# A change to a kernel

A Trainium2 kernel in Tile. Each change is traced through the code before it is run; then its result is given, and at the end why.

## The inputs

From the reference program:

~~~python
D_MODEL = 1024
BATCH = 1
SEQ = 1024
DEPTH = 2
N_A = DEPTH // 2
N_B = DEPTH - N_A
HEAD_DIM = 64
MIX_WIDTH = D_MODEL
MEM_HEADS = 4
MEM_WIDTH = MEM_HEADS * HEAD_DIM
MEM_LEN = 256
CONV_CH = MIX_WIDTH - MEM_WIDTH
CONV_K = 3
NSA_HEADS = CONV_CH // HEAD_DIM
NSA_KV_GROUPS = 2
NSA_HPG = NSA_HEADS // NSA_KV_GROUPS
N_BRANCH = 3
NSA_Q_WIDTH = NSA_HEADS * HEAD_DIM
NSA_GATE_WIDTH = NSA_HEADS * N_BRANCH
CMP_LEN = 32
CMP_STRIDE = 16
CMP_HIDDEN = 256
SEL_BLOCK = 64
SEL_TOPK = 16
N_LOCAL_SEL = 2
WINDOW = 512
Q_BLOCK = 128
REL_BUCKETS = 32
REL_MAX_DIST = 1024
FF_DIM = 4 * D_MODEL
EPS = 1e-6
NEG = -1e30
FORCE_SCORE = 1e4
kernel_name = "yoco_shortconv_nsa_hybrid"
_drawn_inputs = setup_inputs
def setup_inputs(seed: int = 0) -> dict:
    key = jax.random.key(seed)
    ks = jax.random.split(key, 22)
    def nrm(k, shape, scale):
        return jax.random.normal(k, shape, jnp.float32) * scale
    def gain(k, shape):
        return 1.0 + 0.1 * jax.random.normal(k, shape, jnp.float32)
    a_in = 3 * CONV_CH + MEM_WIDTH
    b_in = NSA_Q_WIDTH + NSA_GATE_WIDTH + MEM_WIDTH
    return {
        "x": nrm(ks[0], (BATCH, SEQ, D_MODEL), 1.0),
        "mem": nrm(ks[1], (BATCH, MEM_LEN, D_MODEL), 1.0),
        "mix_norm": gain(ks[2], (DEPTH, D_MODEL)),
        "a_w_in": nrm(ks[3], (N_A, D_MODEL, a_in), D_MODEL ** -0.5),
        "a_conv_w": nrm(ks[4], (N_A, CONV_K, CONV_CH), CONV_K ** -0.5),
        "b_w_in": nrm(ks[5], (N_B, D_MODEL, b_in), D_MODEL ** -0.5),
        "b_q_gain": gain(ks[6], (N_B, HEAD_DIM)),
        "kv_norm": gain(ks[7], (D_MODEL,)),
        "w_kv_shared": nrm(ks[8], (D_MODEL, 6 * NSA_KV_GROUPS * HEAD_DIM), D_MODEL ** -0.5),
        "k_gain": gain(ks[9], (N_BRANCH, HEAD_DIM)),
        "cmp_pos": nrm(ks[10], (2, CMP_LEN, HEAD_DIM), 0.1),
        "cmp_w1": nrm(ks[11], (2, CMP_LEN * HEAD_DIM, CMP_HIDDEN), (CMP_LEN * HEAD_DIM) ** -0.5),
        "cmp_w2": nrm(ks[12], (2, CMP_HIDDEN, HEAD_DIM), CMP_HIDDEN ** -0.5),
        "rel_bias": nrm(ks[13], (REL_BUCKETS, NSA_HEADS), 0.5),
        "mem_norm": gain(ks[14], (D_MODEL,)),
        "mem_w_kv": nrm(ks[15], (DEPTH, D_MODEL, 2 * MEM_WIDTH), D_MODEL ** -0.5),
        "mem_q_gain": gain(ks[16], (DEPTH, HEAD_DIM)),
        "mem_k_gain": gain(ks[17], (DEPTH, HEAD_DIM)),
        "w_out": nrm(ks[18], (DEPTH, MIX_WIDTH, D_MODEL), MIX_WIDTH ** -0.5),
        "mlp_norm": gain(ks[19], (DEPTH, D_MODEL)),
        "w_up": nrm(ks[20], (DEPTH, D_MODEL, FF_DIM), D_MODEL ** -0.5),
        "w_down": nrm(ks[21], (DEPTH, FF_DIM, D_MODEL), FF_DIM ** -0.5),
    }
def setup_inputs(seed=0):
    import zlib
    import numpy as np
    out = dict(_drawn_inputs(seed))
    spreads = {}
    factors = {'b_q_gain': 8.0,
     'kv_norm': 3.485,
     'k_gain': 8.0,
     'cmp_pos': 3.876,
     'mem_norm': 7.456,
     'mem_q_gain': 8.0,
     'mem_k_gain': 8.0}
    for name, (base, spread) in spreads.items():
        noise = np.random.default_rng([zlib.crc32(name.encode()), seed]).standard_normal(out[name].shape)
        drawn = base * np.exp(spread * noise) if base else spread * noise
        out[name] = __import__('jax').numpy.asarray(drawn.astype(out[name].dtype))
    for name, factor in factors.items():
        out[name] = (out[name] * factor).astype(out[name].dtype)
    return out
~~~

## The kernel

This version passes the check below. Parts that the changes do not touch are left out, as marked.

~~~python
import math
from contextlib import ExitStack
import concourse.bass as bass
import concourse.tile as tile
from concourse import mybir
from concourse._compat import with_exitstack
F32 = mybir.dt.float32
F32R = mybir.dt.float32r
AF = mybir.ActivationFunctionType
OP = mybir.AluOpType
AX = mybir.AxisListType
S, D, FF = 1024, 1024, 4096
CH = 512
KT = D // 128
HD = 64
# ... lines 16 to 20 left out
NY = 127
XC = 16 * NY
WP = XA + XB
# ... lines 24 to 26 left out
C_MIXG, C_MLPG, C_KVG, C_MEMG = 0, 16, 32, 40
# ... lines 28 to 30 left out
NPRM = C_POS + 32
def f(ap):
    return ap.bitcast(F32)
@with_exitstack
def trunk(ctx: ExitStack, tc: tile.TileContext, a, out):
    nc = tc.nc
    consts = ctx.enter_context(tc.tile_pool(name="consts", bufs=1))
    sb = ctx.enter_context(tc.tile_pool(name="sb", bufs=1))
    psum = ctx.enter_context(tc.tile_pool(name="psum", bufs=1, space=bass.MemoryType.PSUM))
    dram = ctx.enter_context(tc.tile_pool(name="dram", bufs=1, space=bass.MemoryType.DRAM))
    V, ACT, POOL, PE, DMA, LD = nc.vector, nc.scalar, nc.gpsimd, nc.tensor, nc.sync, nc.gpsimd
    ident = consts.tile([128, 128], F32, name="ident")
    DMA.dma_start(ident, a["ident"])
    ind2 = consts.tile([128, 2], F32, name="ind2")
    DMA.dma_start(ind2, a["ind2"])
    ones = consts.tile([128, 1], F32, name="ones")
    V.memset(ones, 1.0)
    prm = consts.tile([128, NPRM], F32, name="prm")
# ... lines 49 to 51 left out
    qg = consts.tile([128, 1], F32, name="qg")
    V.tensor_scalar(qg, prm[:, C_BQG:C_BQG + 1], HD ** -0.5, None, op0=OP.mult)
    mqg = consts.tile([128, 2], F32, name="mqg")
    V.tensor_scalar(mqg, prm[:, C_MQG:C_MQG + 2], HD ** -0.5, None, op0=OP.mult)
    nkg = consts.tile([128, 2], F32, name="nkg")
    V.tensor_scalar(nkg, prm[:, C_KG:C_KG + 2], -1.0, None, op0=OP.mult)
    nkcg = consts.tile([128, 1], F32, name="nkcg")
    V.tensor_scalar(nkcg, prm[:, C_KCG:C_KCG + 1], -1.0, None, op0=OP.mult)
    nmkg = consts.tile([128, 2], F32, name="nmkg")
    V.tensor_scalar(nmkg, prm[:, C_MKG:C_MKG + 2], -1.0, None, op0=OP.mult)
    halo = consts.tile([128, 6, 2], F32, name="halo")
# ... lines 63 to 79 stand in the diff
    tcd = scratch("tcd", [128, 12, N_CSTRIP], F32)
    def tmp(name="tmp"):
        return sb.tile([128, CH], F32, name=name, tag="tmp", bufs=4)
    def bank(tag, bufs, name):
        return psum.tile([128, 512], F32, name=name, tag=tag, bufs=bufs)
# ... lines 85 to 90 left out
    def pv_bank(name="pv"):
        return bank("pv", 1, name)
    def split(src, H, L):
        ACT.activation(H, src, AF.Copy)
        V.tensor_tensor(L, src, f(H), op=OP.subtract)
    def three(ps, wH, wL, xH, xL, start, stop):
        PE.matmul(ps, wH, xH, start=start, stop=False)
        PE.matmul(ps, wH, xL, start=False, stop=False)
        PE.matmul(ps, wL, xH, start=False, stop=stop)
    units, dma_done, split_done = [], {}, {}
    def reg(ap):
        units.append(ap)
        return len(units) - 1
    def w_dma(n):
        if n < len(units) and n not in dma_done:
            t = sb.tile([128, 1024], F32, name="wraw", tag="wraw", bufs=2)
            DMA.dma_start(t, units[n])
            dma_done[n] = t
    def w_split(n):
        if n < len(units) and n not in split_done:
            w_dma(n)
            H = sb.tile([128, 1024], F32R, name="wH", tag="wH", bufs=2)
            L = sb.tile([128, 1024], F32R, name="wL", tag="wL", bufs=2)
# ... lines 114 to 121 left out
    def dense(n, hs, nk=KT, ntok=CH):
        H, L = w_get(n)
        Hv = H.rearrange("p (k c) -> p k c", c=128)
        Lv = L.rearrange("p (k c) -> p k c", c=128)
        ps = mm_bank()
        for k in range(nk):
            three(ps[:, :ntok], Hv[:, k], Lv[:, k], hs[k][0], hs[k][1], k == 0, k == nk - 1)
        return ps
    def token_r(sq, rhs, nv, scale, npart=128, ntok=CH):
        nt = ntok // 128
        ps = tr_bank("ss")
        for j in range(nt):
            PE.matmul(ps[:, nv * j:nv * (j + 1)], sq[:npart, 128 * j:128 * (j + 1)], rhs[:npart],
                      start=True, stop=True)
        ms = sb.tile([128, 8], F32, name="ms", tag="ms", bufs=3)
        V.tensor_scalar(ms[:, :nt * nv], ps[:, :nt * nv], scale, EPS, op0=OP.mult, op1=OP.add)
        r = sb.tile([128, 8], F32, name="r", tag="rr", bufs=3)
        POOL.tensor_tensor(r[:, :nt * nv], ms[:, :nt * nv], half[:, :nt * nv], op=OP.pow)
        return r
    def bcast_r(r, nv, ntok=CH):
        ps = tr_bank("rb")
        nt = ntok // 128
        if nv > 1:
            w = tmp("rw")
            V.tensor_copy(w[:, :ntok].rearrange("p (n d) -> p n d", d=128 // nv),
                          r[:, :nt * nv, None].to_broadcast([128, nt * nv, 128 // nv]))
        for j in range(nt):
# ... lines 149 to 195 stand in the diff
        DMA.dma_start(dst, f(vt))
    def bias_setup():
        rvs = sb.tile([12, 512], F32, name="rvs", tag="tmp", bufs=4)
        tab = consts.tile([33, 12], F32, name="tab")
        DMA.dma_start(tab, a["table"])
        for j in range(NRV // 512):
            oh = sb.tile([33, 512], F32, name="oh", tag="tmp", bufs=4)
            DMA.dma_start(oh, a["onehot"][:, 512 * j:512 * (j + 1)])
            ps = lg_bank("rv")
            PE.matmul(ps[:12, :], tab, oh, start=True, stop=True)
            rvs = sb.tile([12, 512], F32, name="rvs", tag="tmp", bufs=4)
            ACT.activation(rvs, ps[:12, :], AF.Copy)
            DMA.dma_start(rvd[:, 512 * j:512 * (j + 1)], rvs)
    def bias_skew(h):
        dst = skd[h][0:128 * (WP + 1)].rearrange("(p w) -> p w", w=WP + 1)[:, :WP]
        DMA.dma_start(dst, rvd[h:h + 1, :WP].to_broadcast([128, WP]))
    def bias_cmp():
        for i in range(8):
            src = rvd[:, WP:WP + XC].rearrange("h (b y) -> b h y", y=NY)
            DMA.dma_start(tcd[16 * i:16 * (i + 1)], src[:, :, 7 - i:7 - i + N_CSTRIP])
    def zero_fill():
        z = consts.tile([128, 128], F32, name="z")
# ... lines 218 to 263 stand in the diff
        split(ps[:np_, :n], H[:np_, :n], L[:np_, :n])
# ... lines 265 to 294 stand in the diff
            o = 128 * (2 * jp + j)
            PE.matmul(lg[:, 256 * j:256 * j + 256], q[:, hf, o:o + 128],
                      kH[:, 256 * h:256 * h + 256], start=True, stop=False)
            PE.matmul(lg[:, 256 * j:256 * j + 256], q[:, hf, o:o + 128],
                      kL[:, 256 * h:256 * h + 256], start=False, stop=True)
        st = sb.tile([128, 8], F32, name="st", tag="st", bufs=4)
        nm, l_, rl = st[:, 0:2], st[:, 2:4], st[:, 4:6]
        V.tensor_reduce(nm, lg.rearrange("p (j m) -> p j m", j=2), axis=AX.X, op=OP.min)
        p = sb.tile([128, 2, 256], F32, name="mp", tag="sw", bufs=2)
# ... lines 304 to 306 left out
        V.reciprocal(rl, l_)
        for j in range(2):
            V.tensor_scalar(p[:, j], p[:, j], rl[:, j:j + 1], None, op0=OP.mult)
        tr = tr_bank()
        for kt in range(2):
            for j in range(2):
                PE.transpose(tr[:, 256 * kt + 128 * j:256 * kt + 128 * j + 128],
                             p[:, j, 128 * kt:128 * kt + 128], ident)
        H, L = pt_split(tr, 128, 512)
        pv = pv_bank()
        for kt in range(2):
# ... lines 318 to 357 stand in the diff
        for hf in range(2):
            h = 2 * t + hf
            s = sb.tile([128, 1272], F32, name="T", tag="T", bufs=2)
            lo = 512 if c == 0 else 0
            rd = skd[h][0:128 * WP].rearrange("(p w) -> p w", w=WP)
            DMA.dma_start(s[:, lo:N_STRIP], rd[:, 127 + lo:127 + N_STRIP])
            if c == 1:
# ... lines 365 to 375 stand in the diff
        nw = 128 * (i + 1 - w0)
# ... lines 377 to 383 stand in the diff
            w = sb.tile([128, 640], F32, name="sw", tag="sw", bufs=2)
            ss.append(s)
            sw.append(w)
            T = ts[hf]
            lhs = q[:, hf, 128 * il:128 * il + 128]
            def logits(kh, kl, base, p0, p1):
                lg = lg_bank()
                PE.matmul(lg[:, :p1 - p0], lhs, kh[:, base + p0:base + p1], start=True, stop=False)
                PE.matmul(lg[:, :p1 - p0], lhs, kl[:, base + p0:base + p1], start=False, stop=True)
                return lg
            def biased(dst, lg, d0, d1, p0, bias, br, n):
                V.tensor_tensor_reduce(dst[:, d0:d1], lg[:, d0 - p0:d1 - p0], bias, 1.0,
                                       3e38 if n == 0 else nm[:, hf, br, n - 1:n],
# ... lines 397 to 409 left out
            for p0, p1 in pieces(max(nw, 256)):
                lg = logits(wH, wL, 128 * w0, p0, p1)
                d0, d1 = p0, min(p1, nw)
                if i >= 4 and p0 == 0:
                    biased(w, lg, 0, 128, 0, T[:, N_STRIP:N_STRIP + 128], 2, n)
                    n += 1
                    d0 = 128
                m = N_STRIP - nw
                biased(w, lg, d0, d1, p0, T[:, m + d0:m + d1], 2, n)
                n += 1
            n2 = n - 1
            ACT.activation(s[:, :nck], s[:, :nck], AF.Exp, bias=nm[:, hf, 0, 0:1], scale=-1.0,
                           accum_out=l_[:, hf, 0:1])
            ACT.activation(s[:, nck:nck + nk], s[:, nck:nck + nk], AF.Exp,
# ... lines 424 to 429 stand in the diff
            for hf in range(2):
                V.tensor_scalar(rl[:, 3 * hf:3 * hf + 1], rl[:, 3 * hf:3 * hf + 1],
                                prm[:, C_VALID:C_VALID + 1], None, op0=OP.mult)
        for hf in range(2):
            for x, x0, x1, br in ((ss[hf], 0, nck, 0), (ss[hf], nck, nck + nk, 1), (sw[hf], 0, nw, 2)):
                V.tensor_scalar(x[:, x0:x1], x[:, x0:x1], rl[:, 3 * hf + br:3 * hf + br + 1], None,
                                op0=OP.mult)
        keys = [(ss, nck + 128 * j, vs[:, j, :]) for j in range(i + 1)]
        keys += [(sw, 128 * j, vw[:, w0 + j, :]) for j in range(nw // 128)]
        pv = pv_bank()
        first = True
        for b0 in range(0, len(keys), 2):
            ks = keys[b0:b0 + 2]
            tr = tr_bank()
            for j, (x, o, _) in enumerate(ks):
                for hf in range(2):
                    PE.transpose(tr[:, 256 * j + 128 * hf:256 * j + 128 * hf + 128],
                                 x[hf][:, o:o + 128], ident)
            H, L = pt_split(tr, 128, 256 * len(ks))
            for j, (_, _, v) in enumerate(ks):
                for x in (H, L):
                    PE.matmul(pv[:, :256], v, x[:, 256 * j:256 * j + 256], start=first, stop=False)
                    first = False
        tr = tr_bank()
        for hf in range(2):
            PE.transpose(tr[:nck, 128 * hf:128 * hf + 128], ss[hf][:, 0:nck], ident)
# ... lines 456 to 479 stand in the diff
        g = tmp("gc")
        ACT.activation(g, ps, AF.Copy)
        conv_sb["c"] = g
    def a_u(c, t, n):
        ps = dense(n, Hs["a", c])
        v = sb.tile([128, CH + 2], F32, name="cv", tag="cv", bufs=1)
        V.tensor_copy(v[:, 0:2], halo[:, t, :])
        V.tensor_tensor(v[:, 2:], ps, conv_sb["c"], op=OP.mult)
        V.tensor_copy(halo[:, t, :], v[:, CH:CH + 2])
        w = prm[:, C_CONV + 3 * t:C_CONV + 3 * t + 3]
        y = tmp("cy")
        ACT.activation(y, v[:, 2:], AF.Copy, scale=w[:, 2:3])
        V.scalar_tensor_tensor(y, v[:, 1:CH + 1], w[:, 1:2], y, op0=OP.mult, op1=OP.add)
        V.scalar_tensor_tensor(y, v[:, 0:CH], w[:, 0:1], y, op0=OP.mult, op1=OP.add)
        conv_sb["y"] = y
    def a_gate_b(c, t, n):
        ps = dense(n, Hs["a", c])
        y = conv_sb["y"]
        V.tensor_tensor(y, ps, y, op=OP.mult)
        H, L = q_tile()
        split(y, H, L)
# ... lines 501 to 512 stand in the diff
        V.tensor_tensor(X[c][t], ps, X[c][t], op=OP.add)
    As = {}
    def up_unit(key, j, n):
        ps = dense(n, Hs[key])
        r = tmp("relu")
        ACT.activation(r, ps, AF.Relu)
        V.tensor_tensor(r, r, r, op=OP.mult)
# ... lines 520 to 526 stand in the diff
            DMA.dma_start(last(t), X[c][t])
    def u_unit(kvi, c, n):
        ps = dense(n, Hs["kv", c])
        t = tmp("u")
        ACT.activation(t, ps, AF.Copy)
# ... lines 532 to 538 stand in the diff
            ps = mm_bank()
            for k in range(KT):
# ... lines 541 to 553 stand in the diff
        ACT.activation(z[:64], ps[:64], AF.Copy)
        tr = tr_bank("gt")
        for j in range(4):
            PE.transpose(tr[:, 36 * j:36 * j + 36], z[:36, 128 * j:128 * j + 128], ident[:36, :36])
        g = consts.tile([128, 4, 36], F32, name=f"gate{c}")
        gf = g.rearrange("p a b -> p (a b)")
        ACT.activation(gf, tr[:, :144], AF.Exp, scale=-1.0)
        V.tensor_scalar(gf, gf, 1.0, None, op0=OP.add)
        V.reciprocal(gf, gf)
        gates[c] = g
    FS = {}
    def cmp_start(kvi, c):
# ... lines 566 to 572 stand in the diff
        F = sb.tile([128, 16, 2, nb], F32, name="F", tag="wraw", bufs=2)
        for g in range(2):
            uv = U[:, g, :16 * (nb + 1)].rearrange("p (c k t) -> p k t c", k=8, t=2)
            for hi in range(2):
                o = F[:, 8 * hi:8 * hi + 8, g, :]
# ... lines 578 to 585 stand in the diff
        nr = 2 * (31 + c)
        FH, FL, ps = FS[kvi]
        H, L = (x.rearrange("p (k c) -> p k c", c=256) for x in w_get(n))
        for k in range(4):
            kk = 4 * j + k
            three(ps[:nr, :256], FH[:, kk], FL[:, kk], H[:, k], L[:, k], kk == 0, kk == 15)
    def cmp_end(kvi, c):
        nb = 31 + c
        nr = 2 * nb
        ps = FS[kvi][2][:nr, :256]
        x = tmp("gx")[:nr, :256]
        ACT.activation(x, ps, AF.Copy)
        t = tmp("gt")[:nr, :256]
        V.tensor_tensor(t, x, x, op=OP.mult)
        V.tensor_scalar(t, t, 0.044715, 1.0, op0=OP.mult, op1=OP.add)
        V.tensor_tensor(t, t, x, op=OP.mult)
        ACT.activation(t, t, AF.Tanh, scale=math.sqrt(2.0 / math.pi))
        V.tensor_scalar(t, t, 0.5, 0.5, op0=OP.mult, op1=OP.add)
        V.tensor_tensor(t, t, x, op=OP.mult)
# ... lines 605 to 611 left out
        b0 = 31 * c
        po = lg_bank("co")
        if kvi == 0:
            for j in range(2):
                PE.matmul(po[:64, :nr], w2[:, j], hT[:, j, :nr], start=(j == 0), stop=(j == 1))
            kc = tmp("kc")
            ACT.activation(kc[:64, :nr], po[:64, :nr], AF.Copy)
            sq = kc[:64, 64:64 + nr]
            V.tensor_tensor(sq, kc[:64, :nr], kc[:64, :nr], op=OP.mult)
            p1 = tr_bank("cs")
            PE.matmul(p1[:nr, 0:1], sq, ones[:64], start=True, stop=True)
            ms = sb.tile([128, 8], F32, name="ms", tag="ms", bufs=3)
            V.tensor_scalar(ms[:nr, 0:1], p1[:nr, 0:1], 1.0 / HD, EPS, op0=OP.mult, op1=OP.add)
            r = sb.tile([128, 8], F32, name="r", tag="rr", bufs=3)
            POOL.tensor_tensor(r[:nr, 0:1], ms[:nr, 0:1], half[:nr, 0:1], op=OP.pow)
            rb = tr_bank("cr")
# ... lines 628 to 721 stand in the diff
        job(s, 0, mem_load, 1)
        for t in range(2):
# ... lines 724 to 776 stand in the diff
    import numpy as np
    g = {k: np.asarray(v) for k, v in i.items()}
    def tiles(w):
        k, n = w.shape
        return w.reshape(k // 128, 128, n // 128, 128).transpose(2, 1, 0, 3).reshape(n // 128, 128, -1)
# ... lines 782 to 785 left out
    d["xT"] = g["x"][0].reshape(2, CH, KT, 128).transpose(0, 2, 3, 1)
    d["memT"] = g["mem"][0].reshape(256, KT, 128).transpose(2, 1, 0)
    w = tiles(g["a_w_in"][0])
# ... lines 789 to 800 left out
    d["wo"] = np.stack([tiles(g["w_out"][l]) for l in range(2)])
    d["wu"] = np.stack([tiles(g["w_up"][l]) for l in range(2)])
    d["wd"] = np.stack([np.stack([tiles(g["w_down"][l][1024 * b:1024 * b + 1024]) for b in range(4)])
                        for l in range(2)])
# ... lines 805 to 862 left out
~~~

## The check

Each version is built for the chip and then run in the instruction-level simulator with its race detector on. The run must end, and the outputs must be finite and agree with the reference within bounds. A version can fail by a data race, a semaphore race, a deadlock, NaN or inf, wrong values, a read of memory that it has not written, or a refusal by the build. The simulator fills memory that was never written with NaN and refuses most reads of bytes that still belong to an earlier tile. Tile gives a tile its slot at its first write; tiles of one tag take their slots in the order in which the code first writes them, while other ready work may be reordered; a deadlock over slots is found when the kernel is built. The race detector takes semaphore waits and drains, with what follows from them, as order. Queue order serves between TensorE's matmuls and transposes, except in the row-tile case below; on another engine it does not order a compute instruction's write after an earlier compute instruction's read, whatever the distance. It also counts as data races, when nothing orders them, two engines on one PSUM bank and 32-partition quadrant, reads included; two matmuls from different row tiles of one tiling mode into one bank and quadrant; and two Pool instructions in which different Q7 cores both read or both write the same 16 partitions, the cores being counted from each operand's start partition. A wait on an engine's compute instruction covers its earlier compute instructions. Most reads of SBUF or PSUM bytes last written under another tensor's name are refused, padding included.

## Change 1, to the kernel above

~~~diff
--- before.py
+++ after.py
@@ -63,17 +63,18 @@
     V.memset(halo, 0.0)
     def scratch(name, shape, dt=F32):
         return dram.tile(shape, dt, name=name)
-    xsd = [scratch(f"xsd{c}", [KT, 128, CH], F32) for c in range(2)]
-    yd = [[scratch(f"yd{c}_{t}", [2, 128, CH]) for t in range(8)] for c in range(2)]
-    qd = [[scratch(f"qd{c}_{t}", [2, 128, CH]) for t in range(6)] for c in range(2)]
-    mqd = [[[scratch(f"mqd{l}_{c}_{t}", [2, 128, CH]) for t in range(2)] for c in range(2)]
+    xsd = [[scratch(f"xsd{c}_{k}", [128, CH]) for k in range(KT)] for c in range(2)]
+    yd = [[[scratch(f"yd{l}_{c}_{t}", [128, 2, CH]) for t in range(8)] for c in range(2)]
+          for l in range(2)]
+    qd = [[scratch(f"qd{c}_{t}", [128, 2, CH]) for t in range(6)] for c in range(2)]
+    mqd = [[[scratch(f"mqd{l}_{c}_{t}", [128, 2, CH]) for t in range(2)] for c in range(2)]
            for l in range(2)]
-    kd = [[scratch(f"kd{b}_{c}", [2, 128, CH]) for c in range(2)] for b in range(2)]
-    vd = [scratch(f"vd{c}", [CH, 4, 128]) for c in range(2)]
-    ud = [scratch(f"ud{kv}", [128, S], F32) for kv in range(2)]
-    kcd = scratch("kcd", [2, 64, 2, 64])
+    kd = [scratch(f"kd{b}", [128, 2, S]) for b in range(2)]
+    vd = scratch("vd", [S, 4, 128])
+    ud = [scratch(f"ud{kv}", [128, S]) for kv in range(2)]
+    kcd = scratch("kcd", [64, 2, 2, 64])
     vcd = scratch("vcd", [2, 64, 128])
-    mkd = [scratch(f"mkd{l}", [2, 2, 128, 256]) for l in range(2)]
+    mkd = [[scratch(f"mkd{l}_{t}", [128, 2, 256]) for t in range(2)] for l in range(2)]
     mvd = [scratch(f"mvd{l}", [256, 4, 128]) for l in range(2)]
     rvd = scratch("rvd", [12, NRV], F32)
     skd = [scratch(f"skd{h}", [128 * (WP + 1)], F32) for h in range(12)]
@@ -149,47 +150,77 @@
             src = w[:, 128 * j:128 * (j + 1)] if nv > 1 else r[:, j:j + 1].to_broadcast([128, 128])
             PE.transpose(ps[:, 128 * j:128 * (j + 1)], src, ident)
         return ps
-    def x_norm(xs, ntok=CH):
+    R, Hs = {}, {}
+    def sq_sum(key, xs, ntok=CH):
         acc = sb.tile([128, CH], F32, name="acc", tag="acc", bufs=1)
         for k in range(KT):
+            x = xs(k)
             if k == 0:
-                ACT.activation(acc[:, :ntok], xs[k], AF.Square)
+                ACT.activation(acc[:, :ntok], x, AF.Square)
             else:
                 q = tmp("sq")
-                ACT.activation(q[:, :ntok], xs[k], AF.Square)
+                ACT.activation(q[:, :ntok], x, AF.Square)
                 V.tensor_add(acc[:, :ntok], acc[:, :ntok], q[:, :ntok])
-        r = token_r(acc, ones, 1, 1.0 / D, ntok=ntok)
-        ps = bcast_r(r, 1, ntok)
-        rs = sb.tile([128, CH], F32, name="rs", tag="rs", bufs=1)
+        R[key] = token_r(acc, ones, 1, 1.0 / D, ntok=ntok)
+    def r_rows(key, ntok=CH):
+        ps = bcast_r(R[key], 1, ntok)
+        rs = sb.tile([128, CH], F32, name="rs", tag="rs", bufs=2)
         ACT.activation(rs[:, :ntok], ps[:, :ntok], AF.Copy)
-        return rs
-    def x_scale(xs, rs, g0, ntok=CH):
+        R[key] = rs
+    def p_tile(k):
+        return (sb.tile([128, CH], F32R, name="pH", tag="pH", bufs=8),
+                sb.tile([128, CH], F32R, name="pL", tag="pL", bufs=8))
+    def q_tile(k=0):
+        return (sb.tile([128, CH], F32R, name="qH", tag="qH", bufs=8),
+                sb.tile([128, CH], F32R, name="qL", tag="qL", bufs=8))
+    def s_tiles():
+        out = []
+        for tag, w, bufs in (("ks", 4, 1), ("kw", 4, 1), ("vs", 2, 1), ("vw", 2, 1), ("T", 2, 2), ("T", 2, 2)):
+            t = sb.tile([128, w, CH], F32R, name="sh", tag=tag, bufs=bufs)
+            out += [t[:, i] for i in range(w)]
+        return lambda k: (out[2 * k], out[2 * k + 1])
+    def x_scale(key, xs, rkey, g0, tiles, ntok=CH):
         hs = []
         for k in range(KT):
             t = tmp("h")
-            V.scalar_tensor_tensor(t[:, :ntok], xs[k], prm[:, g0 + k:g0 + k + 1], rs[:, :ntok],
+            V.scalar_tensor_tensor(t[:, :ntok], xs(k), prm[:, g0 + k:g0 + k + 1], R[rkey][:, :ntok],
                                    op0=OP.mult, op1=OP.mult)
-            H = sb.tile([128, CH], F32R, name="pH", tag="pH", bufs=9)
-            L = sb.tile([128, CH], F32R, name="pL", tag="pL", bufs=9)
+            H, L = tiles(k)
             split(t[:, :ntok], H[:, :ntok], L[:, :ntok])
             hs.append((H[:, :ntok], L[:, :ntok]))
-        return hs
-    def head_norm(ps, gcol, dsts, ntok=CH):
-        raw = tmp("raw")
+        Hs[key] = hs
+    def head_norm(ps, gcol, dst, ntok=CH):
+        raw = sb.tile([128, CH], F32, name="raw", tag="raw", bufs=2)
         ACT.activation(raw[:, :ntok], ps[:, :ntok], AF.Copy)
         q = tmp("sq")
         V.tensor_tensor(q[:, :ntok], raw[:, :ntok], raw[:, :ntok], op=OP.mult)
-        rb = bcast_r(token_r(q, ind2, 2, 1.0 / HD, ntok=ntok), 2, ntok)
-        n = tmp("hn")
-        V.scalar_tensor_tensor(n[:, :ntok], raw[:, :ntok], gcol, rb[:, :ntok],
-                               op0=OP.mult, op1=OP.mult)
-        H = sb.tile([128, CH], F32R, name="hnH", tag="hnH", bufs=1)
-        L = sb.tile([128, CH], F32R, name="hnL", tag="hnL", bufs=1)
-        split(n[:, :ntok], H[:, :ntok], L[:, :ntok])
-        DMA.dma_start(dsts[0], f(H)[:, :ntok])
-        DMA.dma_start(dsts[1], f(L)[:, :ntok])
+        def sums():
+            r = token_r(q, ind2, 2, 1.0 / HD, ntok=ntok)
+            defer(1, lambda: scaled(r))
+        def scaled(r):
+            rb = bcast_r(r, 2, ntok)
+            n = tmp("hn")
+            V.scalar_tensor_tensor(n[:, :ntok], raw[:, :ntok], gcol, rb[:, :ntok],
+                                   op0=OP.mult, op1=OP.mult)
+            o = sb.tile([128, 2, CH], F32R, name="hn", tag="hn", bufs=1)
+            split(n[:, :ntok], o[:, 0, :ntok], o[:, 1, :ntok])
+            DMA.dma_start(dst, f(o)[:, :, :ntok])
+        defer(1, sums)
+    late = []
+    def defer(n, fn):
+        late.append([n, fn])
+    def tick():
+        due = [x for x in late if x[0] <= 1]
+        late[:] = [x for x in late if x[0] > 1]
+        for x in late:
+            x[0] -= 1
+        for x in due:
+            x[1]()
+    def flush():
+        while late:
+            tick()
     def v_rows(ps, dst):
-        vt = sb.tile([128, 4, 128], F32R, name="vt", tag="vt", bufs=1)
+        vt = sb.tile([128, 4, 128], F32R, name="vt", tag="hn", bufs=1)
         src = ps.rearrange("p (h d) -> p h d", d=64)
         ACT.activation(vt[:, :, :64], src, AF.Copy)
         V.tensor_tensor(vt[:, :, 64:], src, f(vt)[:, :, :64], op=OP.subtract)
@@ -218,46 +249,48 @@
         V.memset(z, 0.0)
         for c in (31, 63):
             for hl in range(2):
-                DMA.dma_start(kcd[hl, :, :, c], z[:64, :2])
+                DMA.dma_start(kcd[:, hl, :, c], z[:64, :2])
             DMA.dma_start(vcd[:, c, :], z[:2, :])
-    memh = []
     def mem_norm():
         xs = []
         for k in range(KT):
             t = sb.tile([128, CH], F32, name="x", tag="x", bufs=9)
             DMA.dma_start(t[:, :256], a["memT"][:, k, :])
             xs.append(t[:, :256])
-        rs = x_norm(xs, 256)
-        for k in range(KT):
-            t = tmp("h")
-            V.scalar_tensor_tensor(t[:, :256], xs[k], prm[:, C_MEMG + k:C_MEMG + k + 1],
-                                   rs[:, :256], op0=OP.mult, op1=OP.mult)
-            j = k % 2
-            if j == 0:
-                H = sb.tile([128, CH], F32R, name="qH", tag="qH", bufs=8)
-                L = sb.tile([128, CH], F32R, name="qL", tag="qL", bufs=8)
-            split(t[:, :256], H[:, 256 * j:256 * j + 256], L[:, 256 * j:256 * j + 256])
-            memh.append((H[:, 256 * j:256 * j + 256], L[:, 256 * j:256 * j + 256]))
+        sq_sum("mem", lambda k: xs[k], 256)
+        r_rows("mem", 256)
+        pair = {}
+        def tiles(k):
+            if k % 2 == 0:
+                pair[0] = q_tile()
+            return tuple(x[:, 256 * (k % 2):256 * (k % 2) + 256] for x in pair[0])
+        x_scale("mem", lambda k: xs[k], "mem", C_MEMG, tiles, 256)
     def mem_k(l, t, n):
-        ps = dense(n, memh, ntok=256)
-        head_norm(ps, nmkg[:, l:l + 1], (mkd[l][0, t], mkd[l][1, t]), 256)
+        ps = dense(n, Hs["mem"], ntok=256)
+        head_norm(ps, nmkg[:, l:l + 1], mkd[l][t], 256)
     def mem_v(l, n0, n1):
         ws = [w_get(n0), w_get(n1)]
         for j in range(2):
             ps = mm_bank()
             for k in range(KT):
                 H, L = (x.rearrange("p (k c) -> p k c", c=256)[:, k % 4] for x in ws[k // 4])
-                xH, xL = (x[:, 128 * j:128 * j + 128] for x in memh[k])
+                xH, xL = (x[:, 128 * j:128 * j + 128] for x in Hs["mem"][k])
                 three(ps[:, :256], xH, xL, H, L, k == 0, k == KT - 1)
             v_rows(ps[:, :256], mvd[l][128 * j:128 * j + 128])
-    def finish(pv, parts):
+    def finish(pv, parts, dst):
         ev = sb.tile([128, 256], F32, name="ev", tag="ev", bufs=2)
         ACT.activation(ev, pv[:, :256], AF.Copy)
         mv = sb.tile([128, 256], F32, name="mv", tag="mv", bufs=2)
-        for (c0, c1), hf, dst in parts:
+        y = sb.tile([128, 256], F32, name="yt", tag="yt", bufs=2)
+        o = sb.tile([128, 2, 256], F32R, name="yo", tag="yo", bufs=1)
+        w = parts[0][0][1] - parts[0][0][0]
+        p0, p1 = 64 * parts[0][1], 64 * parts[-1][1] + 64
+        for (c0, c1), hf in parts:
             lo, ot = 64 * hf, 64 * (1 - hf)
             DMA.dma_start(mv[lo:lo + 64, c0:c1], ev[ot:ot + 64, c0:c1])
-            POOL.tensor_tensor(dst, ev[lo:lo + 64, c0:c1], mv[lo:lo + 64, c0:c1], op=OP.add)
+            POOL.tensor_tensor(y[lo:lo + 64, :w], ev[lo:lo + 64, c0:c1], mv[lo:lo + 64, c0:c1], op=OP.add)
+        split(y[p0:p1, :w], o[p0:p1, 0, :w], o[p0:p1, 1, :w])
+        DMA.dma_start(dst[p0:p1], f(o)[p0:p1, :, :w])
     def pt_split(ps, np_, n):
         H = sb.tile([128, 512], F32R, name="ptH", tag="ptH", bufs=2)
         L = sb.tile([128, 512], F32R, name="ptL", tag="ptL", bufs=2)
@@ -265,30 +298,28 @@
         return H, L
     def load_q(src):
         q = sb.tile([128, 2, CH], F32R, name="qs", tag="qs", bufs=2)
-        LD.dma_start(q[0:64], src[0].rearrange("(h p) q -> p h q", h=2))
-        LD.dma_start(q[64:128], src[1].rearrange("(h p) q -> p h q", h=2))
+        for i in range(2):
+            LD.dma_start(q[64 * i:64 * i + 64], src[:, i, :].rearrange("(h p) q -> p h q", h=2))
         return q
     memkv = {}
     def mem_load(l):
-        kH = sb.tile([128, 1088], F32R, name="kHH", tag="kHH", bufs=1)
-        kL = sb.tile([128, 1088], F32R, name="kLL", tag="kLL", bufs=1)
-        for i, t in enumerate((kH, kL)):
-            for b in range(2):
-                for tt in range(2):
-                    LD.dma_start(
-                        t[64 * b:64 * b + 64, 512 * tt:512 * tt + 512].rearrange("p (h m) -> p h m", h=2),
-                        mkd[l][i, tt].rearrange("(h p) m -> p h m", h=2))
+        flush()
+        k = sb.tile([128, 2, 1088], F32R, name="ks", tag="ks", bufs=1)
+        for b in range(2):
+            for h in range(4):
+                LD.dma_start(k[64 * b:64 * b + 64, :, 256 * h:256 * h + 256],
+                             mkd[l][h // 2][64 * (h % 2):64 * (h % 2) + 64])
         v = sb.tile([128, 9, 128], F32R, name="vs", tag="vs", bufs=1)
-        for kt in range(2):
-            LD.dma_start(v[:, 4 * kt:4 * kt + 4], mvd[l][128 * kt:128 * kt + 128])
-        memkv[l] = (kH, kL, v)
-    mem_y = {}
+        LD.dma_start(v[:, :8].rearrange("p (k h) w -> p k h w", k=2),
+                     mvd[l].rearrange("(k p) h w -> p k h w", p=128))
+        memkv[l] = (k[:, 0], k[:, 1], v)
+    mem_q = {}
     def mem_start(l, c, t):
-        mem_y[l, c, t] = (load_q(mqd[l][c][t]),
-                          sb.tile([128, CH], F32, name="yt", tag="yt", bufs=2))
+        flush()
+        mem_q[l, c, t] = load_q(mqd[l][c][t])
     def mem_unit(l, c, t, hf, jp):
         kH, kL, v = memkv[l]
-        q, y = mem_y[l, c, t]
+        q = mem_q[l, c, t]
         h = 2 * t + hf
         lg = lg_bank()
         for j in range(2):
@@ -318,40 +349,28 @@
             for i, x in enumerate((H, L)):
                 PE.matmul(pv[:, :256], v[:, 4 * kt + h, :], x[:, 256 * kt:256 * kt + 256],
                           start=(kt == 0 and i == 0), stop=(kt == 1 and i == 1))
-        finish(pv, [((0, 256), hf, y[64 * hf:64 * hf + 64, 256 * jp:256 * jp + 256])])
-    def y_out(c, t, y):
-        H = sb.tile([128, CH], F32R, name="hnH", tag="hnH", bufs=1)
-        L = sb.tile([128, CH], F32R, name="hnL", tag="hnL", bufs=1)
-        split(y, H, L)
-        DMA.dma_start(yd[c][t][0], f(H))
-        DMA.dma_start(yd[c][t][1], f(L))
-    def mem_end(l, c, t):
-        y_out(c, 6 + t, mem_y[l, c, t][1])
+        finish(pv, [((0, 256), hf)], yd[l][c][6 + t][:, :, 256 * jp:256 * jp + 256])
     kv, strips, nsa, gates = {}, {}, {}, {}
     def pieces(n):
         m = -(-n // 512)
         w = -(-n // (m * 32)) * 32
         return [(s, min(s + w, n)) for s in range(0, n, w)]
     def nsa_load(c, g):
+        flush()
         nck, nt = 32 * (c + 1), CH * (c + 1)
-        kH = sb.tile([128, 1088], F32R, name="kHH", tag="kHH", bufs=1)
-        kL = sb.tile([128, 1088], F32R, name="kLL", tag="kLL", bufs=1)
-        wH = sb.tile([128, 1024], F32R, name="kwH", tag="kwH", bufs=1)
-        wL = sb.tile([128, 1024], F32R, name="kwL", tag="kwL", bufs=1)
+        k = sb.tile([128, 2, 1088], F32R, name="ks", tag="ks", bufs=1)
+        w = sb.tile([128, 2, 1024], F32R, name="kw", tag="kw", bufs=1)
         for b in range(2):
-            pr = slice(64 * b, 64 * b + 64)
-            for i, (s, w) in enumerate(((kH, wH), (kL, wL))):
-                LD.dma_start(s[pr, :nck], kcd[i, :, g, :nck])
-                for cc in range(c + 1):
-                    LD.dma_start(s[pr, nck + CH * cc:nck + CH * cc + CH], kd[0][cc][i, 64 * g:64 * g + 64])
-                    LD.dma_start(w[pr, CH * cc:CH * cc + CH], kd[1][cc][i, 64 * g:64 * g + 64])
+            pr, gr = slice(64 * b, 64 * b + 64), slice(64 * g, 64 * g + 64)
+            LD.dma_start(k[pr, :, :nck], kcd[:, :, g, :nck])
+            LD.dma_start(k[pr, :, nck:nck + nt], kd[0][gr, :, :nt])
+            LD.dma_start(w[pr, :, :nt], kd[1][gr, :, :nt])
         vs = sb.tile([128, 9, 128], F32R, name="vs", tag="vs", bufs=1)
         vw = sb.tile([128, 8, 128], F32R, name="vw", tag="vw", bufs=1)
-        for cc in range(c + 1):
-            LD.dma_start(vs[:, 4 * cc:4 * cc + 4], vd[cc][:, g, :].rearrange("(k p) w -> p k w", p=128))
-            LD.dma_start(vw[:, 4 * cc:4 * cc + 4], vd[cc][:, 2 + g, :].rearrange("(k p) w -> p k w", p=128))
+        LD.dma_start(vs[:, :nt // 128], vd[:nt, g, :].rearrange("(k p) w -> p k w", p=128))
+        LD.dma_start(vw[:, :nt // 128], vd[:nt, 2 + g, :].rearrange("(k p) w -> p k w", p=128))
         LD.dma_start(vs[:nck, 8, :], vcd[g, :nck, :])
-        kv[c, g] = (kH, kL, wH, wL, vs, vw)
+        kv[c, g] = (k[:, 0], k[:, 1], w[:, 0], w[:, 1], vs, vw)
     def nsa_start(c, t):
         q = load_q(qd[c][t])
         ts = []
@@ -365,11 +384,12 @@
                 DMA.dma_start(s[:, N_STRIP:N_STRIP + 128], rd[:, XA + 127:XA + 255])
             DMA.dma_start(s[:, 1152:1272], tcd[:, h, :])
             ts.append(s)
-        nsa[c, t] = (q, ts, sb.tile([128, CH], F32, name="yt", tag="yt", bufs=2))
-    def nsa_unit(c, t, il):
+        nsa[c, t] = (q, ts)
+    part = {}
+    def nsa_a(c, t, il):
         g = t // 3
         kH, kL, wH, wL, vs, vw = kv[c, g]
-        q, ts, y = nsa[c, t]
+        q, ts = nsa[c, t]
         i = 4 * c + il
         nck, nk = 32 * (c + 1), 128 * (i + 1)
         w0 = max(0, i - 4)
@@ -377,7 +397,6 @@
         st = sb.tile([128, 40], F32, name="st3", tag="st3", bufs=3)
         nm = st[:, 0:18].rearrange("p (a b c) -> p a b c", a=2, b=3)
         l_ = st[:, 18:24].rearrange("p (a b) -> p a b", a=2)
-        rl = st[:, 24:30]
         ss, sw = [], []
         for hf in range(2):
             s = sb.tile([128, 1088], F32, name="ss", tag="ss", bufs=2)
@@ -424,6 +443,15 @@
                            bias=nm[:, hf, 1, n1:n1 + 1], scale=-1.0, accum_out=l_[:, hf, 1:2])
             ACT.activation(w[:, :nw], w[:, :nw], AF.Exp, bias=nm[:, hf, 2, n2:n2 + 1], scale=-1.0,
                            accum_out=l_[:, hf, 2:3])
+        part[c, t, il] = (ss, sw, st)
+    def nsa_b(c, t, il):
+        vs, vw = kv[c, t // 3][4:]
+        i = 4 * c + il
+        nck, nk = 32 * (c + 1), 128 * (i + 1)
+        w0 = max(0, i - 4)
+        nw = 128 * (i + 1 - w0)
+        ss, sw, st = part.pop((c, t, il))
+        rl = st[:, 24:30]
         V.reciprocal(rl, st[:, 18:24])
         V.tensor_tensor(rl, rl, gates[c][:, il, 6 * t:6 * t + 6], op=OP.mult)
         if i == 0:
@@ -456,24 +484,14 @@
         H, L = pt_split(tr, nck, 256)
         PE.matmul(pv[:, :256], vs[:nck, 8, :], H[:nck, :256], start=False, stop=False)
         PE.matmul(pv[:, :256], vs[:nck, 8, :], L[:nck, :256], start=False, stop=True)
-        cols = slice(128 * il, 128 * il + 128)
-        finish(pv, [((0, 128), 0, y[0:64, cols]), ((128, 256), 1, y[64:128, cols])])
-    def nsa_end(c, t):
-        y_out(c, t, nsa[c, t][2])
-    X, Hs, Qs, R = {}, {}, {}, {}
+        finish(pv, [((0, 128), 0), ((128, 256), 1)], yd[1][c][t][:, :, 128 * il:128 * il + 128])
+    X, Qs = {}, {}
+    def x_tile(src):
+        t = sb.tile([128, CH], F32, name="x", tag="x", bufs=9)
+        DMA.dma_start(t, src)
+        return t
     def x_load(c, src):
-        X[c] = []
-        for k in range(KT):
-            t = sb.tile([128, CH], F32, name="x", tag="x", bufs=9)
-            DMA.dma_start(t, src(k))
-            X[c].append(t)
-    def norm_stage(key, c, g0, again=False):
-        if not again:
-            R[c] = x_norm(X[c])
-        Hs[key] = x_scale(X[c], R[c], g0)
-    def q_tile():
-        return (sb.tile([128, CH], F32R, name="qH", tag="qH", bufs=8),
-                sb.tile([128, CH], F32R, name="qL", tag="qL", bufs=8))
+        X[c] = [x_tile(src(k)) for k in range(KT)]
     conv_sb = {}
     def a_gate_c(c, t, n):
         ps = dense(n, Hs["a", c])
@@ -501,12 +519,12 @@
         Qs[c][t] = (H, L)
     def a_qmem(c, t, n):
         ps = dense(n, Hs["a", c])
-        head_norm(ps, mqg[:, 0:1], (mqd[0][c][t][0], mqd[0][c][t][1]))
-    def y_load(c, ts):
+        head_norm(ps, mqg[:, 0:1], mqd[0][c][t])
+    def y_load(l, c, ts):
         for t in ts:
             H, L = q_tile()
-            LD.dma_start(H, yd[c][t][0])
-            LD.dma_start(L, yd[c][t][1])
+            LD.dma_start(H, yd[l][c][t][:, 0, :])
+            LD.dma_start(L, yd[l][c][t][:, 1, :])
             Qs[c][t] = (H, L)
     def out_unit(c, t, n):
         ps = dense(n, Qs[c])
@@ -520,7 +538,7 @@
         H, L = q_tile()
         split(r, H, L)
         As[j] = (H, L)
-    def down_unit(c, t, n, last):
+    def down_unit(c, t, last, n):
         ps = dense(n, As)
         V.tensor_tensor(X[c][t], ps, X[c][t], op=OP.add)
         if last is not None:
@@ -532,7 +550,7 @@
         DMA.dma_start(ud[kvi][:, CH * c:CH * c + CH], t)
     def k_unit(br, c, n):
         ps = dense(n, Hs["kv", c])
-        head_norm(ps, nkg[:, br:br + 1], (kd[br][c][0], kd[br][c][1]))
+        head_norm(ps, nkg[:, br:br + 1], kd[br][:, :, CH * c:CH * c + CH])
     def v_units(c, n0, n1):
         ws = [w_get(n0), w_get(n1)]
         for j in range(4):
@@ -541,13 +559,13 @@
                 H, L = (x.rearrange("p (k c) -> p k c", c=256)[:, k % 4] for x in ws[k // 4])
                 xH, xL = (x[:, 128 * j:128 * j + 128] for x in Hs["kv", c][k])
                 three(ps[:, :256], xH, xL, H, L, k == 0, k == KT - 1)
-            v_rows(ps[:, :256], vd[c][128 * j:128 * j + 128])
+            v_rows(ps[:, :256], vd[CH * c + 128 * j:CH * c + 128 * j + 128])
     def q_unit(c, t, n):
         ps = dense(n, Hs["b", c])
-        head_norm(ps, qg[:, 0:1], (qd[c][t][0], qd[c][t][1]))
+        head_norm(ps, qg[:, 0:1], qd[c][t])
     def b_qmem(c, t, n):
         ps = dense(n, Hs["b", c])
-        head_norm(ps, mqg[:, 1:2], (mqd[1][c][t][0], mqd[1][c][t][1]))
+        head_norm(ps, mqg[:, 1:2], mqd[1][c][t])
     def gate_unit(c, n):
         ps = dense(n, Hs["b", c])
         z = tmp("z")
@@ -566,7 +584,7 @@
         nb = 31 + c
         t0 = 0 if c == 0 else 496
         n = 16 * (nb + 1)
-        U = sb.tile([128, 2, 528], F32, name="U2", tag="T", bufs=2)
+        U = sb.tile([128, 2, 528], F32, name="U2", tag="ss", bufs=2)
         for g in range(2):
             DMA.dma_start(U[0:64, g, :n], ud[kvi][64 * g:64 * g + 64, t0:t0 + n])
             DMA.dma_start(U[64:128, g, :n - 1], ud[kvi][64 * g:64 * g + 64, t0 + 1:t0 + n])
@@ -578,8 +596,8 @@
                 i0 = uv[:, :, 0, hi:hi + nb]
                 pos = prm[:, C_POS + 16 * kvi + 8 * hi:C_POS + 16 * kvi + 8 * hi + 8]
                 V.tensor_tensor(o, i0, pos[:, :, None].to_broadcast([128, 8, nb]), op=OP.add)
-        FH = sb.tile([128, 16, 2 * nb], F32R, name="FH", tag="kwH", bufs=1)
-        FL = sb.tile([128, 16, 2 * nb], F32R, name="FL", tag="kwL", bufs=1)
+        FH = sb.tile([128, 16, 2 * nb], F32R, name="FH", tag="qs", bufs=2)
+        FL = sb.tile([128, 16, 2 * nb], F32R, name="FL", tag="qs", bufs=2)
         split(F.rearrange("p k g c -> p k (g c)"), FH, FL)
         FS[kvi] = (FH, FL, mm_bank("hid"))
     def cmp_unit(kvi, c, j, n):
@@ -628,94 +646,104 @@
             PE.transpose(rb[:64, :nr], r[:nr, 0:1].to_broadcast([nr, 64]), ident[:nr, :nr])
             kn = kc[:64, 128:128 + nr]
             V.scalar_tensor_tensor(kn, kc[:64, :nr], nkcg[:64, 0:1], rb[:64, :nr], op0=OP.mult, op1=OP.mult)
-            o = sb.tile([64, 2, 64], F32R, name="kco", tag="hnH", bufs=1)
+            o = sb.tile([64, 2, 64], F32R, name="kco", tag="hn", bufs=1)
             split(kn, o[:, 0, :nr], o[:, 1, :nr])
             for i in range(2):
-                DMA.dma_start(kcd[i, :, :, b0:b0 + nb], f(o)[:, i, :nr].rearrange("p (g c) -> p g c", g=2))
+                DMA.dma_start(kcd[:, i, :, b0:b0 + nb], f(o)[:, i, :nr].rearrange("p (g c) -> p g c", g=2))
         else:
             for j in range(2):
                 PE.matmul(po[:nr, :64], hT[:, j, :nr], w2[:, j], start=(j == 0), stop=(j == 1))
-            o = sb.tile([64, 128], F32R, name="vco", tag="hnL", bufs=1)
+            o = sb.tile([64, 128], F32R, name="vco", tag="hn", bufs=1)
             split(po[:nr, :64], o[:nr, :64], o[:nr, 64:])
             for g in range(2):
                 DMA.dma_start(vcd[g, b0:b0 + nb, :], f(o)[nb * g:nb * g + nb, :])
-    def job(lst, cost, fn, *args):
-        lst.append((cost, fn, args))
     U = 5.2
-    def a_in_jobs(c):
-        m, s = [], []
-        job(m, 1, lambda: Qs.__setitem__(c, {}))
-        job(m, 1, x_load, c, lambda k: a["xT"][c, k])
-        job(m, 4, norm_stage, ("a", c), c, C_MIXG)
+    def job(lst, cost, fn, *args, w=()):
+        lst.append((cost, fn, args, w))
+    def conv_jobs(m, c, t):
         w = a["a_w"]
-        def conv(t):
-            job(m, U, a_gate_c, c, t, reg(w[2 + 3 * t]))
-            job(m, U, a_u, c, t, reg(w[3 + 3 * t]))
-            job(m, U, a_gate_b, c, t, reg(w[4 + 3 * t]))
-        for t in range(2):
-            job(m, U, a_qmem, c, t, reg(w[t]))
-        if c == 0:
-            memkv_jobs(m, 0)
-            memkv_jobs(m, 1)
-        for t in range(6):
-            conv(t)
+        job(m, U, a_gate_c, c, t, w=[w[2 + 3 * t]])
+        job(m, U, a_u, c, t, w=[w[3 + 3 * t]])
+        job(m, U, a_gate_b, c, t, w=[w[4 + 3 * t]])
+    def mema_jobs(c):
+        s = []
         job(s, 0, mem_load, 0)
         for t in range(2):
             job(s, 0, mem_start, 0, c, t)
             for hf in range(2):
                 for jp in range(2):
-                    job(s, 2, mem_unit, 0, c, t, hf, jp)
-            job(s, 0, mem_end, 0, c, t)
-        return m, s
-    def memkv_jobs(m, l):
+                    job(s, 2.6, mem_unit, 0, c, t, hf, jp)
+        return s
+    def memkv_jobs(l):
+        m = []
         w, v = a["mk_w"][l], a["mv_w"][l]
         for t in range(2):
-            job(m, U / 2, mem_k, l, t, reg(w[t]))
-        job(m, U, mem_v, l, reg(v[0]), reg(v[1]))
+            job(m, U / 2, mem_k, l, t, w=[w[t]])
+        job(m, U, mem_v, l, w=[v[0], v[1]])
+        return m
+    def a_norm_jobs(c):
+        m = []
+        src = lambda k: x_tile(a["xT"][c, k])
+        if c == 0:
+            job(m, 0, x_load, c, lambda k: a["xT"][c, k])
+            src = lambda k: X[c][k]
+        job(m, 0, sq_sum, ("a", c), src)
+        job(m, 0, r_rows, ("a", c))
+        job(m, 0, x_scale, ("a", c), src, ("a", c), C_MIXG, p_tile)
+        job(m, 0, lambda: Qs.__setitem__(c, {}))
+        return m
     def out_jobs(c, l):
         m = []
         if l == 1:
             job(m, 0, lambda: Qs.__setitem__(c, {}))
+            job(m, 0, y_load, 1, c, list(range(8)))
             job(m, 0, x_load, c, lambda k: xsd[c][k])
-            job(m, 0, y_load, c, list(range(8)))
         else:
-            job(m, 0, y_load, c, [6, 7])
+            if c == 1:
+                job(m, 0, x_load, c, lambda k: a["xT"][c, k])
+            job(m, 0, y_load, 0, c, [6, 7])
         for t in range(8):
-            job(m, U, out_unit, c, t, reg(a["wo"][l, t]))
+            job(m, U, out_unit, c, t, w=[a["wo"][l, t]])
         return m
     def mlp_jobs(c, l):
         m = []
-        job(m, 1, norm_stage, ("m", c), c, C_MLPG + 8 * l)
+        job(m, 0, sq_sum, ("m", c), lambda k: X[c][k])
+        job(m, 0, r_rows, ("m", c))
+        job(m, 0, x_scale, ("m", c), lambda k: X[c][k], ("m", c), C_MLPG + 8 * l, p_tile)
         for b in range(4):
             for j in range(8):
-                job(m, U, up_unit, ("m", c), j, reg(a["wu"][l, 8 * b + j]))
+                job(m, U, up_unit, ("m", c), j, w=[a["wu"][l, 8 * b + j]])
             last = None
             if b == 3:
                 last = (lambda t: xsd[c][t]) if l == 0 else (lambda t: out[c, t])
             for t in range(8):
-                job(m, U, down_unit, c, t, reg(a["wd"][l, b, t]), last)
+                job(m, U, down_unit, c, t, last, w=[a["wd"][l, b, t]])
         return m
     def kvb_jobs(c):
         m = []
         w = a["kv_w"]
-        job(m, 1, norm_stage, ("kv", c), c, C_KVG)
+        hold = {}
+        job(m, 3, sq_sum, ("b", c), lambda k: X[c][k])
+        job(m, 3, r_rows, ("b", c))
+        job(m, 3, x_scale, ("kv", c), lambda k: X[c][k], ("b", c), C_KVG, lambda k: hold.setdefault(0, s_tiles())(k))
         for i in range(2):
-            job(m, U, u_unit, i, c, reg(w[i]))
+            job(m, U, u_unit, i, c, w=[w[i]])
         for br in range(2):
-            job(m, U, k_unit, br, c, reg(w[2 + br]))
-        job(m, 2 * U, v_units, c, reg(a["kvv_w"][0]), reg(a["kvv_w"][1]))
-        job(m, 1, norm_stage, ("b", c), c, C_MIXG + 8, True)
+            job(m, U, k_unit, br, c, w=[w[2 + br]])
+        job(m, 2 * U, v_units, c, w=[a["kvv_w"][0], a["kvv_w"][1]])
+        job(m, 3, x_scale, ("b", c), lambda k: x_tile(xsd[c][k]), ("b", c), C_MIXG + 8,
+            lambda k: hold.setdefault(1, s_tiles())(k))
         for i in range(2):
             job(m, 1, cmp_start, i, c)
             for j in range(4):
-                job(m, 1.3, cmp_unit, i, c, j, reg(a["cw1"][i, j]))
+                job(m, 1.3, cmp_unit, i, c, j, w=[a["cw1"][i, j]])
             job(m, 1, cmp_end, i, c)
         w = a["b_w"]
-        job(m, U, gate_unit, c, reg(w[6]))
+        job(m, U, gate_unit, c, w=[w[6]])
         for t in range(2):
-            job(m, U, b_qmem, c, t, reg(w[7 + t]))
+            job(m, U, b_qmem, c, t, w=[w[7 + t]])
         for t in range(6):
-            job(m, U, q_unit, c, t, reg(w[t]))
+            job(m, U, q_unit, c, t, w=[w[t]])
         return m
     def attn_jobs(c):
         s = []
@@ -724,53 +752,77 @@
             job(s, 0, mem_start, 1, c, t)
             for hf in range(2):
                 for jp in range(2):
-                    job(s, 2, mem_unit, 1, c, t, hf, jp)
-            job(s, 0, mem_end, 1, c, t)
+                    job(s, 2.6, mem_unit, 1, c, t, hf, jp)
         for t in range(6):
             if t % 3 == 0:
                 job(s, 0, nsa_load, c, t // 3)
             job(s, 0, nsa_start, c, t)
             for il in range(4):
-                i = 4 * c + il
-                job(s, 0.9 * (i + 1 + min(i + 1, 5)) + 1, nsa_unit, c, t, il)
-            job(s, 0, nsa_end, c, t)
+                n = 4 * c + il + 1
+                n += min(n, 5)
+                job(s, 0.22 * n + 0.3, nsa_a, c, t, il)
+                job(s, 0.44 * n + 0.4, nsa_b, c, t, il)
         return s
-    def merge(m, s, head=0, tail=0):
-        tot_m = sum(x[0] for x in m[head:len(m) - tail]) or 1
+    def merge(m, s):
+        tot_m = sum(x[0] for x in m) or 1
         tot_s = sum(x[0] for x in s) or 1
+        res = []
         em = es = 0.0
         si = 0
-        for mi, (cost, fn, args) in enumerate(m):
-            fn(*args)
-            if head <= mi < len(m) - tail:
-                em += cost
-                while si < len(s) and es <= em / tot_m * tot_s:
-                    s[si][1](*s[si][2])
-                    es += s[si][0]
-                    si += 1
-            if mi == len(m) - tail - 1:
-                while si < len(s):
-                    s[si][1](*s[si][2])
-                    si += 1
-    zero_fill()
-    mem_norm()
+        for x in m:
+            res.append(x)
+            em += x[0]
+            while si < len(s) and es / tot_s <= em / tot_m - 1e-9:
+                res.append(s[si])
+                es += s[si][0]
+                si += 1
+        return res + s[si:]
     plan = []
-    m0, s0 = a_in_jobs(0)
+    pre = []
+    job(pre, 0, bias_setup)
+    job(pre, 0, zero_fill)
+    plan += a_norm_jobs(0)
+    plan += pre
+    job(plan, 0, mem_norm)
+    for t in range(2):
+        job(plan, U, a_qmem, 0, t, w=[a["a_w"][t]])
+    conv_jobs(plan, 0, 0)
+    plan += memkv_jobs(0)
+    conv_jobs(plan, 0, 1)
+    m = []
+    conv_jobs(m, 0, 2)
+    m += memkv_jobs(1)
+    for t in range(3, 6):
+        conv_jobs(m, 0, t)
+    s = mema_jobs(0)
     for h in range(12):
-        s0.append((0, bias_skew, (h,)))
-    s0.insert(0, (0, bias_setup, ()))
-    s0.append((0, bias_cmp, ()))
-    plan.append((m0, s0, 12, 1))
-    plan.append((out_jobs(0, 0) + mlp_jobs(0, 0) + kvb_jobs(0), [], 0, 0))
-    m1, s1 = a_in_jobs(1)
-    plan.append((m1, s1, 5, 1))
-    mm_ = out_jobs(1, 0) + mlp_jobs(1, 0)
-    plan.append((mm_, attn_jobs(0), 0, 0))
-    plan.append((kvb_jobs(1), [], 0, 0))
-    plan.append((out_jobs(0, 1) + mlp_jobs(0, 1), attn_jobs(1), 0, 0))
-    plan.append((out_jobs(1, 1) + mlp_jobs(1, 1), [], 0, 0))
-    for p in plan:
-        merge(*p)
+        job(s, 0, bias_skew, h)
+    job(s, 0, bias_cmp)
+    plan += merge(m[:-1], s) + m[-1:]
+    plan += out_jobs(0, 0)
+    m = mlp_jobs(0, 0)
+    plan += m[:-8] + a_norm_jobs(1) + m[-8:]
+    m = []
+    for t in range(2):
+        job(m, U, a_qmem, 1, t, w=[a["a_w"][t]])
+    for t in range(6):
+        conv_jobs(m, 1, t)
+    plan += m[:4]
+    m = m[4:]
+    s = mema_jobs(1)
+    plan += merge(m[:8], s)
+    m = m[8:] + out_jobs(1, 0) + mlp_jobs(1, 0)
+    s = kvb_jobs(0) + attn_jobs(0)
+    plan += merge(m, s)
+    m = out_jobs(0, 1) + mlp_jobs(0, 1)
+    s = kvb_jobs(1) + attn_jobs(1)
+    plan += merge(m[:-4], s) + m[-4:]
+    plan += out_jobs(1, 1) + mlp_jobs(1, 1)
+    jobs = [(fn, args + tuple(reg(x) for x in w), bool(w)) for _, fn, args, w in plan]
+    for fn, args, dense_ in jobs:
+        fn(*args)
+        if dense_:
+            tick()
 _DEV = ["xT", "memT", "a_w", "b_w", "kv_w", "kvv_w", "mk_w", "mv_w", "wo", "wu", "wd", "cw1", "cw2",
         "prm", "table", "onehot", "ident", "ind2"]
 def _layout(i):
~~~

### Trace

1. Hunks in order.
- Scratch: `xsd`, `yd`, `qd`, `mqd`, `kd`, `vd`, `kcd`, `mkd` get new shapes. `yd` is now per layer.
- Norms: `x_norm` becomes `sq_sum` plus `r_rows` (`rs` bufs 2). `pH`/`pL` go from 9 to 8. `s_tiles` borrows tags ks, kw, vs, vw and T. `head_norm` is cut into deferred parts with tags `raw` (2) and `hn` (1), and `defer`/`tick`/`flush` are added.
- `mem_norm` is rebuilt, still with 8 tiles of tag `x`, bufs=9. `finish` splits and stores `y` itself (`yt` [128,256], `yo`).
- `mem_load` and `nsa_load` merge DMAs. `kHH`/`kLL` become `ks`, and `kwH`/`kwL` become `kw`.
- `nsa_unit` becomes `nsa_a`/`nsa_b`. `x_tile` is added and `norm_stage` removed.
- The cmp tiles move: `U2` to `ss`, `FH`/`FL` to `qs`, and `kco`/`vco` to `hn`.
- The job lists are rebuilt. `reg` runs over the final plan, and `merge` returns a list.

2. Space. The printed per-partition changes are:
- `pH`/`pL`: −4096
- `rs`: +2048
- `raw`: +4096
- `hnH`+`hnL`+`vt` (6144) to `hn` (4096): −2048
- `yt`: 2×2048 to 2×1024, −2048
- `yo`: +2048

The sum is 0 bytes. `ks` = 2·1088·4 = 8704, equal to the two old 4352 tiles. `kw` = 8192, as before. `FH` at nb=32 is 16·64·4 = 4096, which equals a `qs` slot. `s_tiles` needs 8192, 8192, 4096, 4096 and 4096 in slots of 8704, 8192, 4608, 4096 and 5088. The footprint equals the passing kernel's, so no space refusal arises here.

3. Deferral. After `a_qmem`, `late` holds `[1, sums]`, and the `tick()` after that same job already finds `x[0] <= 1`. So `sums` runs at once. It defers `scaled` to the tick after the next dense job. Could `raw` with two slots be outrun? At the second head norm the tick runs `scaled1` and then `sums2`. The third `raw` takes the slot that `scaled1` released. `q` is read by `sums` before any later job's `tmp`. That closes, and `rr` (3) holds one live `r` across one dense job.

4. Deferred stores and loads. Could `mem_load` read `mkd` before `scaled` is traced? It begins with `flush()`, and so do `mem_start` and `nsa_load`. `nsa_start` has none, but `nsa_load` or earlier `mem_start` flushes come after all `q_unit` jobs in the same `s`. No head norm of chunk c's `qd` follows, so the DRAM writes precede the reads in the traced order.

5. Shapes. `mkd[l][t]` is [128,2,256], and `dst` receives `f(o)[:, :, :256]`. `mem_load` reads 64 rows by 2 by 256 into `k[..., 256h:256h+256]`. `kd[br][:, :, CH*c:...]` is [128,2,512]. For `kcd[:, hl, :, c]` the shape is [64,2] against `z[:64, :2]`. In `finish` with hf=1, p0=64 and p1=128, and `dst[64:128]` is [64,2,256]. All agree.

6. `x` slots: bufs=9. Who holds them? Take the plan from its start:
- `plan += a_norm_jobs(0)`. With `c == 0` its first job is `x_load, c, lambda k: a["xT"][c, k]`. That is eight `x_tile` calls, each written by its DMA, so slots 0 to 7 hold `X[0][0..7]`.
- The next jobs, `sq_sum` and `x_scale`, only read them.
- `plan += pre` adds `bias_setup` and `zero_fill`, which use no `x` tile.
- `job(plan, 0, mem_norm)` then does `t = sb.tile([128, CH], F32, name="x", tag="x", bufs=9)` eight times, with a DMA each, before any of them is read.

7. Are the `X[0]` slots free by then? Their later accessors are searched for. `out_jobs(0, 0)` has l=0 and c=0, so neither `x_load` branch is taken (`if c == 1` guards the reload). `out_unit` does `V.tensor_tensor(X[c][t], ps, X[c][t], op=OP.add)` on these same tiles. After that come `mlp_jobs(0, 0)` and `kvb_jobs(0)`'s `sq_sum`. A release depends on all accessors, so none of the eight is released before `out_unit`.

8. Trips of the `mem_norm` loop. At k=0 the memory tile takes slot 8, the last one. At k=1 a tenth live tile is wanted. Slots 0 to 7 wait for the last access of `X[0]`. Slot 8 waits for `x_scale("mem", ...)` to read `xs[0]`.

9. Can slot 8 be released first? `x_scale` needs `R["mem"]`. That comes from `sq_sum` over all of `xs[0..7]`, `xs[1]` included, and `xs[1]` has no slot. Can an `X[0]` slot be released? `out_unit(0, 0)` runs `dense(n, Qs[0])` over eight entries. Entries 6 and 7 come from `y_load(0, 0, [6, 7])`, which reads what `mem_unit` stored. `mem_unit` needs `mkd`/`mvd`, made from `Hs["mem"]`, which is `mem_norm`'s own result. The cycle is closed.

10. Can reordering save it? Tiles of one tag are first written in code order, and `X[0]` precedes the memory tiles. The old code called `mem_norm()` directly before any job, so its eight tiles were dead before `x_load(0)`. That order is gone.

11. The other `x` users. `a_norm_jobs(1)` streams one `x_tile` at a time beside `X[0]`: 8+1 fits. For chunk 1, `x_load` follows eight dense conv jobs. The `x_scale` for kv (es=6 of 221.2) is due once em passes 11.3, after the third dense job, so `X[0]` is dead by then. The `x_scale` for b streams `xsd[0]` beside `X[1]`: 9 again. Only `mem_norm` breaks the count.

12. `qH`: memory takes 4 slots and conv 0 to 2 take 3, and `memkv_jobs(1)` ends the memory use before conv 3. `rs`: ("b",0) and ("m",1) make 2. Both fit.

13. Weighing. Steps 6 to 9 give 16 tiles needed at once in 9 slots, with a true dependency cycle on every schedule. It is met while the kernel is built, ahead of any race or numeric question. The forecast is a slot deadlock at `mem_norm`'s second `x` tile.

Verdict before the run: it deadlocks (chance of passing: 3 in 100).

### Result

The version deadlocked.

~~~text
DeadlockException: Deadlock detected!
Tile cv_907 (needed by I-908, InstTensorCopy from kernel.py::504) is waiting for a slot of tag 'cv' (without tag= or offset=, a tile's tag is its name) of pool 'sb' (bufs=1); all of that tag's slots are held by cv_623.
Tile x_348 (needed by I-349, InstDMACopy from kernel.py::258) is waiting for a slot of tag 'x' (without tag= or offset=, a tile's tag is its name) of pool 'sb' (bufs=9); all of that tag's slots are held by x_183, x_185, x_187, x_189, x_191, x_193, x_195, x_197, x_346.
Tile wH_709 (needed by I-711, InstActivation from kernel.py::95) is waiting for a slot of tag 'wH' (without tag= or offset=, a tile's tag is its name) of pool 'sb' (bufs=2); all of that tag's slots are held by wH_631, wH_667.
Tile wraw_766 (needed by I-767, InstDMACopy from kernel.py::108) is waiting for a slot of tag 'wraw' (without tag= or offset=, a tile's tag is its name) of pool 'sb' (bufs=2); all of that tag's slots are held by wraw_671, wraw_713.
If the tiles on a line above must be live at the same time, raise bufs= for their tag or give some of them another tag.
  line 910, in kernel: with _tile.TileContext(nc) as tc:
~~~

## Trying a fix

Steps 6 to 9 found it: `x_348` is the second memory tile, the nine holders are the eight `X[0]` tiles and `x_346`, the first memory tile. `mem_norm` must be queued before `a_norm_jobs(0)`, so that its tiles can die before `out_unit` needs `X[0]`.

~~~diff
--- before.py
+++ after.py
@@ -782,7 +782,7 @@
     job(pre, 0, bias_setup)
     job(pre, 0, zero_fill)
+    job(plan, 0, mem_norm)
     plan += a_norm_jobs(0)
     plan += pre
-    job(plan, 0, mem_norm)
     for t in range(2):
         job(plan, U, a_qmem, 0, t, w=[a["a_w"][t]])
~~~

The eight memory tiles now come first in tag `x` and are released by their own `x_scale`, which needs nothing of `X[0]`. `qH` still holds four memory tiles, `rs` two at most, and no space is added. The remaining risk is a fault hidden so far: `mm_bank("hid")` now lives across interleaved dense jobs on a bank count that is left out, and `x_load(0)` is queued before the last reads of `X[1]`. The latter seems free of a cycle. Chance of passing: 70 in 100.

The patched version passed the check.

The run confirms that putting `mem_norm` first ends the slot deadlock and that no fault behind it fails the check, the open bank count included; the patched version was not run on a chip. The patch cures the fault. The word "must" in the try is too strong: the run shows that this order is enough, not that it is the only cure. It gives up the change's early `x_load(0)`: beside eight memory tiles, one `X[0]` tile finds a free slot. The moved and interleaved jobs were not tested one by one.

## Why change 1 failed

The rule that decides the case comes from the section on the check and the message: a slot is given at first write, in code order within a tag, and it is freed only after the tile's last use. The `cv`, `wH` and `wraw` lines of the message are likely downstream of the stall over `x`.

Before the change, `mem_norm()` was called before any `x_load`, so its tiles could die without anything of `X[0]`.

On a chip. The build stops while the instructions are being ordered, so no program exists and nothing reaches a chip.

The trace in hindsight. The forecast was right, and steps 6 to 9 decided it.

Step 11, "Only `mem_norm` breaks the count", is false. In `out_jobs(0, 1)`, `x_load` writes eight `x` tiles in code order before `kvb_jobs(1)` reads the eight of `X[1]`: 16 in 9 slots. Those reads need nothing from the new tiles, so other ready work can free the slots. The patched version keeps this and passes.

Step 12, "`rs`: ("b",0) and ("m",1) make 2", names the wrong pair. ("b",0) is last read after 15 dense jobs (40.2/221.2·416 = 75.6) and ("m",1) comes after 16. The pair that overlaps is ("b",1) and ("m",0). It still fits two slots.

The patched version settles the doubts on deferral and space.

To carry over. When a change moves a load ahead of another user of the same tag, count the live tiles at each first write. Past `bufs`, check whether the holders' last readers depend on the tile that waits or on a later tile of its tag, by data or through slots of other tags: here they did in `mem_norm`, but not in `out_jobs(0, 1)`.
